# A change to a kernel

A Trainium2 kernel in raw Bass. Each change is traced through the code before it is run; then its result is given, and at the end why.

## The inputs

From the reference program:

~~~python
D_MODEL = 2048
BATCH = 1
SEQ = 128
DEPTH = 1
DEC_BATCH = 1
DEC_SEQ = 512
PAST_LEN = 256
GRID_W = 64
Q_BLOCK = 128
ROPE_THETA = 10000.0
EPS = 1e-6
H_A = 8
DK_A = 64
DV_A = 2 * DK_A
H_B = 8
KV_B = 2
DH_B = 128
G_B = H_B // KV_B
A_Q = H_A * 2 * DK_A
A_K = H_A * 2 * DK_A
A_V = H_A * DV_A
A_G = H_A * DV_A
B_Q = H_B * DH_B
B_K = KV_B * DH_B
B_V = KV_B * DH_B
B_G = H_B * DH_B
D_IN = A_Q + A_K + A_V + A_G + B_Q + B_K + B_V + B_G
D_MIX = A_V + B_Q
SPLIT_POINTS = [int(s) for s in np.cumsum([A_Q, A_K, A_V, A_G, B_Q, B_K, B_V])]
kernel_name = "hymba_diff_gqa_diffusion_step"
_drawn_inputs = setup_inputs
def setup_inputs(seed: int = 0) -> dict:
    key = jax.random.key(seed)
    ks = jax.random.split(key, 24)
    f = jnp.float32
    nrm = lambda k, s: jax.random.normal(k, s, f)
    d = D_MODEL
    return {
        "x_prompt": nrm(ks[0], (BATCH, SEQ, d)),
        "x_sample": nrm(ks[1], (DEC_BATCH, DEC_SEQ, d)),
        "cache_diff_k": nrm(ks[2], (DEC_BATCH, DEPTH, PAST_LEN, H_A, 2 * DK_A)),
        "cache_diff_v": nrm(ks[3], (DEC_BATCH, DEPTH, PAST_LEN, H_A, DV_A)),
        "cache_gqa_k": nrm(ks[4], (DEC_BATCH, DEPTH, PAST_LEN, KV_B, DH_B)),
        "cache_gqa_v": nrm(ks[5], (DEC_BATCH, DEPTH, PAST_LEN, KV_B, DH_B)),
        "c": nrm(ks[6], (DEC_BATCH, d)),
        "c_ctx": nrm(ks[7], (d,)),
        "w_ada": nrm(ks[8], (DEPTH, d, 3 * d)) * (0.5 * d ** -0.5),
        "b_ada": nrm(ks[9], (DEPTH, 3 * d)) * 0.02,
        "g_norm": 1.0 + 0.05 * nrm(ks[10], (DEPTH, d)),
        "w_in": nrm(ks[11], (DEPTH, d, D_IN)) * d ** -0.5,
        "lam_q1": nrm(ks[12], (DEPTH, H_A, DK_A)) * 0.1,
        "lam_k1": nrm(ks[13], (DEPTH, H_A, DK_A)) * 0.1,
        "lam_q2": nrm(ks[14], (DEPTH, H_A, DK_A)) * 0.1,
        "lam_k2": nrm(ks[15], (DEPTH, H_A, DK_A)) * 0.1,
        "subln_g": 1.0 + 0.05 * nrm(ks[16], (DEPTH, DV_A)),
        "q_norm_g": 1.0 + 0.05 * nrm(ks[17], (DEPTH, DH_B)),
        "k_norm_g": 1.0 + 0.05 * nrm(ks[18], (DEPTH, DH_B)),
        "w_out": nrm(ks[19], (DEPTH, D_MIX, d)) * D_MIX ** -0.5,
        "g_final": 1.0 + 0.05 * nrm(ks[20], (d,)),
    }
def setup_inputs(seed=0):
    import zlib
    import numpy as np
    out = dict(_drawn_inputs(seed))
    spreads = {}
    factors = {'cache_diff_k': 2.778,
     'cache_gqa_k': 8.0,
     'cache_gqa_v': 8.0,
     'lam_q1': 6.767,
     'lam_k1': 6.133,
     'lam_q2': 8.0,
     'lam_k2': 8.0,
     'subln_g': 8.0,
     'q_norm_g': 8.0}
    for name, (base, spread) in spreads.items():
        noise = np.random.default_rng([zlib.crc32(name.encode()), seed]).standard_normal(out[name].shape)
        drawn = base * np.exp(spread * noise) if base else spread * noise
        out[name] = __import__('jax').numpy.asarray(drawn.astype(out[name].dtype))
    for name, factor in factors.items():
        out[name] = (out[name] * factor).astype(out[name].dtype)
    return out
~~~

## The kernel

This version passes the check below. Parts that the changes do not touch are left out, as marked.

~~~python
import math
from contextlib import ExitStack
import numpy as np
import concourse.bass as bass
from concourse import mybir
F32 = mybir.dt.float32
F32R = mybir.dt.float32r
ALU = mybir.AluOpType
ACT = mybir.ActivationFunctionType
AX_X = mybir.AxisListType.X
P = 128
D_MODEL = 2048
KT = D_MODEL // P
TILES = 5
LAT = 4
PAST = 2
NKEY = (LAT + PAST) * P
H_A, DK_A = 8, 64
H_B, KV_B, DH = 8, 2, 128
NCOL = 512
LAM_INIT = 0.8 - 0.6 * math.exp(0.0)
EPS = 1e-6
GRID_W = 64
# ... lines 24 to 27 left out
KV_IT = 0
G_IT = 1
D_IT = G_IT + H_B // 2
OUT_IT = D_IT + H_A
OUTS = D_MODEL // NCOL
Y_LEFT = D_MODEL // 2
ITS = OUT_IT + OUTS
RING = 3
W_RING = 4
W_AHEAD = 3
RAW_RING = 2
# ... lines 39 to 56 stand in the diff
OPEN = 4
FIRST_TILES, LATER_TILES = (0, 1, 2), (3, 4)
OPEN_UNITS = [(q, t) for tiles in (FIRST_TILES, LATER_TILES) for q in range(OPEN) for t in tiles]
OPEN_Z = [(SEG_OF[q], t) for q, t in OPEN_UNITS if q % 2]
def seg_start(q):
# ... lines 62 to 66 left out
def chore_step(it, s):
    return s - SPLIT_K if it == G_IT else s
def z_turn(it, t):
    return TILES * (it + PARTS) + t + 1
# ... lines 71 to 148 left out
for _k in range(KT):
    _it, _s = G_IT + 1 + _k // len(GATE_EARLY), GATE_EARLY[_k % len(GATE_EARLY)]
    GATE_SUMS[(_it, _s)] = (0, [_k])
    if _k + 1 < KT:
        GATE_LOADS[divmod(KT * _it + _s + 1, KT)] = [(0, _k + 1)]
GATE_LOADS[(G_IT + 1, 1)] = [(0, 0)]
GATE_SUM_AT[(D_IT + 1, 0)] = GATE_ROWS_AT[(D_IT + 1, 0)] = GATE_OUT_AT[(D_IT + 1, 3)] = 0
for _cc in range(1, OUTS):
    _it = OUT_IT + _cc
    for _i, (_p, _s) in enumerate(GATE_PLACES[_cc]):
        GATE_SUMS[(OUT_IT + _p, _s)] = (_cc, [2 * _i, 2 * _i + 1])
# ... lines 160 to 181 stand in the diff
        first[key] = len(place)
        for b in banks:
            place.append((b, used[b]))
            used[b] += 1
    take("VEC", [2])
    def block(c):
        take(("ADA", c), [c % 2])
        take(("COLS", c), [c % 2])
    for i in range(len(FIRST_TILES) * HT_GROUPS):
        take(("HT", i), [RING + i % TILES])
    for i, (g, t) in enumerate((g, t) for g in range(HT_GROUPS) for t in LATER_TILES):
        take(("HT", HT_GROUPS * t + g), [(RING + 3, RING + 4, 2)[i % 3]])
    for c in range(BLOCKS):
        block(c)
    b = 0
    for it in range(ITS):
# ... lines 198 to 210 left out
TURN, PLACE = count_turns()
HT_USES = [sum(PLACE[TURN[("HT", i)]][0] == RING + t for i in range(TILES * HT_GROUPS)) for t in range(TILES)]
def build(nc, x_prompt, x_sample, cache_diff_k, cache_diff_v, cache_gqa_k, cache_gqa_v, c, c_ctx, w_ada,
# ... lines 214 to 253 left out
    cs_t, e = place("cs_t", [P, 32], F32, e)
# ... lines 255 to 274 left out
    x_sb, e = place("x_sb", [P, TILES, D_MODEL], F32, r2)
# ... lines 276 to 294 left out
    gate_acc1, e0 = place("gate_acc1", [P, 2, NCOL], F32, e0)
# ... lines 296 to 298 left out
    gate_b, _ = place("gate_b", [P, 2, NCOL], F32, rs0)
# ... lines 300 to 304 left out
    ada_rows = new("ada_rows", [P, 512])
    vec = new("vec", [P, 96])
    cs = new("cs", [P, 32])
    mod_a = new("mod_a", [P, KT, 2])
    mod_b = new("mod_b", [P, KT, 2])
    lam = new("lam", [P, 4, H_A])
    small = new("small", [P, 6, TILES, 2])
    stat = new("stat", [P, 2, 16])
# ... lines 313 to 318 stand in the diff
        banks = ring + [z_ps[:, t, :] for t in range(TILES)]
        def sem(name):
            return ctx.enter_context(nc.semaphore(name))
        x_in = [sem(f"x_in{t}") for t in range(TILES)]
        vec_in, lam_in, rope_in, norm_in = sem("vec_in"), sem("lam_in"), sem("rope_in"), sem("norm_in")
        ada_in = [sem(f"ada_in{b}") for b in range(ADA_RING)]
        raw_in = [sem(f"raw_in{b}") for b in range(RAW_RING)]
        raw_first = [sem(f"raw_first{b}") for b in range(RAW_RING)]
# ... lines 327 to 332 stand in the diff
        w_hi_done, w_lo_done = sem("w_hi_done"), sem("w_lo_done")
        tile_done, z_full, z_free = sem("tile_done"), sem("z_full"), sem("z_free")
        bank_full = [sem(f"bank_full{b}") for b in range(RING + TILES)]
        bank_free = [sem(f"bank_free{b}") for b in range(RING + TILES)]
        act_chain, dve_chain, pool_chain = sem("act_chain"), sem("dve_chain"), sem("pool_chain")
        kv_in = sem("kv_in")
        qk_ready = sem("qk_ready")
        qk_hi_done = sem("qk_hi_done")
        v_hi_done, v_lo_done = sem("v_hi_done"), sem("v_lo_done")
        sq_ready, zr_ready, zn_ready = sem("sq_ready"), sem("zr_ready"), sem("zn_ready")
        g_exp, g_one, g_inv, g_ready = sem("g_exp"), sem("g_one"), sem("g_inv"), sem("g_ready")
        tail_done, max_ready, exp_done, p_ready = sem("tail_done"), sem("max_ready"), sem("exp_done"), sem("p_ready")
        pt_hi_done = sem("pt_hi_done")
        o_part, o_sq, o_rstd, og_ready = sem("o_part"), sem("o_sq"), sem("o_rstd"), sem("og_ready")
        gr_ready = sem("gr_ready")
        row_out, row_in = ([sem(f"row_{w}{b}") for b in range(2)] for w in ("out", "in"))
        o_hi_done, o_lo_done = sem("o_hi_done"), sem("o_lo_done")
        state_out = sem("state_out")
        lam_ready = sem("lam_ready")
        gate0_in, gate_in = sem("gate0_in"), [sem(f"gate_in{b}") for b in range(2)]
        gate_summed, gate_bias, gate_out = sem("gate_summed"), sem("gate_bias"), sem("gate_out")
        sel_set = sem("sel_set")
        gate_b_in, x_add_in, gf_in = sem("gate_b_in"), sem("x_add_in"), sem("gf_in")
        y_add, y_sq, y_weighted, y_rstd = sem("y_add"), sem("y_sq"), sem("y_weighted"), sem("y_rstd")
        y_left, y_right, y_out = sem("y_left"), sem("y_right"), sem("y_out")
        def wait_full(eng, n):
            b, i = PLACE[n]
            eng.wait_ge(bank_full[b], i + 1)
        def wait_free(eng, n):
            b, i = PLACE[n]
            eng.wait_ge(bank_free[b], i + 1)
        def RB(n):
            return banks[PLACE[n][0]]
        def free_sem(n):
            return bank_free[PLACE[n][0]]
# ... lines 368 to 375 left out
        def linker(eng, s):
            n = [0]
            def link(ins):
                n[0] += 1
                ins.then_inc(s, 1)
                eng.wait_ge(s, n[0])
# ... lines 382 to 448 left out
        def ada_slot(m):
            c_, _ = ada_place(m)
            ks = 8 // ADA_TILES[c_]
            return ada_raw[:, m % ADA_RING, :].rearrange("p (k u n) -> p k u n", k=ks, u=2), ks
        def load_w(eng, j):
# ... lines 454 to 463 left out
            if it == KV_IT:
                for u in range(2):
                    eng.dma_start(dst[:, u, :], w_v[:, s + u, KB0:KB0 + NCOL]).then_inc(landed, 16)
# ... lines 467 to 471 left out
            else:
                c0 = NCOL * (it - OUT_IT)
                for u in range(2):
                    eng.dma_start(dst[:, u, :], wo_v[:, MIX[s + u], c0:c0 + NCOL]).then_inc(landed, 16)
        def h_copies(eng_copy, eng, t, odd):
            for g in range(odd, HT_GROUPS, 2):
                h_copy(eng_copy, eng, t, g)
        def h_copy(eng_copy, eng, t, g):
            per = KT // HT_GROUPS
            n = TURN[("HT", HT_GROUPS * t + g)]
            wait_full(eng, n)
            eng_copy(xn_t[:, per * g:per * (g + 1), P * t:P * (t + 1)],
                     RB(n)[:, :].rearrange("p (k q) -> p k q", k=per)).then_inc(free_sem(n), 1)
        @block.sync
        def _(sp):
            def load_ada(n):
                m = n - ADA_RING
                if m >= 0:
                    c_, e = ada_place(m)
                    if e == ADA_LOADS[c_] - 1:
                        wait_full(sp, TURN[("ADA", c_)])
# ... lines 493 to 495 left out
                dst, ks = ada_slot(n)
# ... lines 497 to 501 left out
            def load_x(t):
                src = x_prompt[0] if t == 0 else xs_v[:, t - 1, :]
                sp.dma_start(x_sb[:, t, :], src).then_inc(x_in[t], 16)
# ... lines 505 to 524 left out
        def _(pe):
# ... lines 526 to 532 left out
            def split_matmul(out, hi_l, lo_l, hi_r, lo_r, start=True, stop=True):
                pe.matmul(out, hi_l, hi_r, start=start, stop=False)
                pe.matmul(out, hi_l, lo_r, start=False, stop=False)
                return pe.matmul(out, lo_l, hi_r, start=False, stop=stop)
            pe.wait_ge(id_set, 2)
# ... lines 538 to 557 stand in the diff
                    filled(ins, n)
            def columns(c_):
                n = TURN[("COLS", c_)]
# ... lines 561 to 567 stand in the diff
                pe.wait_ge(x_hat, t + 1)
                n = TURN[("HT", HT_GROUPS * t + g)]
                bank = claim(n)
                for u in range(KT // HT_GROUPS):
                    kt = KT // HT_GROUPS * g + u
                    ins = pe.transpose(bank[:, P * u:P * (u + 1)], x_sb[:, t, P * kt:P * (kt + 1)], ident[:, :])
                filled(ins, n)
            def input_pieces(q, t):
                for kind, c_, e in ADA_PIECES.get(TILES * q + t, []):
                    if kind == "ADA":
                        modulation(c_, e)
                    else:
                        columns(c_)
            def project_tile(q, t):
                (_, k0, k1), s, b = SEGMENTS[SEG_OF[q]], ORDER[q][1], q % W_RING
                tok = slice(P * t, P * (t + 1))
                return split_matmul(z_ps[:, t, :], xt_hi[:, s, tok], xt_lo[:, s, tok], w_hi[:, b, :],
                                    w_lo[:, b, :], start=(s == k0), stop=(s == k1 - 1))
# ... lines 586 to 606 left out
            def step_qk(a, part):
# ... lines 608 to 613 left out
                bank = claim(n)
# ... lines 615 to 630 left out
            def s_pair(n, t, tails):
                q0 = P * (t - 1) if t else LAT * P
                rows = [slice(DK_A * c_, DK_A * (c_ + 1)) for c_ in range(2)]
# ... lines 634 to 660 left out
            def step_s(a, t, part):
# ... lines 662 to 668 left out
                if t == 0:
                    c_, k0, kn, q0 = part, NKEY, P, LAT * P
                else:
                    (c_, u), q0 = divmod(part, 2), P * (t - 1)
                    k0, kn = ((0, 512), (512, NKEY - 512))[u]
# ... lines 674 to 676 left out
            def step_t(a, t, part):
# ... lines 678 to 680 left out
                bank = claim(turn)
# ... lines 682 to 685 left out
            def step_v(a, t):
# ... lines 687 to 690 left out
                bank = claim(n)
# ... lines 692 to 707 left out
            def step_gt(a, t):
                n = TURN[("GT", a, t)]
                pe.wait_ge(gr_ready, n_step(a, t) + 1)
                bank = claim(n)
# ... lines 712 to 714 left out
            def step_o(a, part):
# ... lines 716 to 718 left out
                bank = claim(n)
# ... lines 720 to 722 left out
            def step_gate(cc):
                n = TURN[("GATE", cc)]
                bank = claim(n)
# ... lines 726 to 728 left out
                for r in range(2):
                    for j in range(4):
                        ins = pe.matmul(bank[32 * j:32 * j + 2, 0:P], gate_sel[:, r, :], acc[:, r, P * j:P * (j + 1)],
                                        start=(r == 0), stop=(r == 1))
                filled(ins, n)
            def open_unit(u):
# ... lines 735 to 737 left out
                if it == KV_IT:
                    pe.wait_ge(h_lo, s + 1 + (2 if t in LATER_TILES else 0))
                if q == 0:
                    pe.wait_ge(bank_free[RING + t], HT_USES[t])
                elif seg_start(q):
                    pe.wait_ge(z_free, z_count(SEG_OF[q] - 1, t))
                ins = project_tile(q, t)
                if seg_end(q):
# ... lines 746 to 753 stand in the diff
                for g in range(HT_GROUPS):
                    h_transposes(t, g)
            for e in range(ADA_LOADS[0]):
                modulation(0, e)
            columns(0)
            for u in range(OPEN * len(FIRST_TILES)):
                open_unit(u)
            for g in range(HT_GROUPS):
# ... lines 762 to 768 stand in the diff
                pieces = pieces_at(it, s)
                def between(t):
                    input_pieces(q, t)
                    for kind, a, tile, part in pieces[t]:
# ... lines 773 to 794 left out
        def _(act):
            link = linker(act, act_chain)
            def copy(out, in_, **kw):
                return act.activation(out, in_, ACT.Copy, **kw)
            act.dma_start(vec_rows[0:16, :], c[0].rearrange("(k q) -> k q", q=P)).then_inc(vec_in, 16)
# ... lines 800 to 824 stand in the diff
            def modulate_first(kt):
                act.wait_ge(mod_ready, 1)
                if kt == 0:
                    for i in (2, 1):
                        wait_free(act, TURN[("HT", len(FIRST_TILES) * HT_GROUPS - i)])
                modulated(kt, slice(P, P * len(FIRST_TILES)), 0)
# ... lines 831 to 842 stand in the diff
            def split_w(kg):
                j = kg // 2
                if j < RAW_RING:
                    act.wait_ge(raw_in[j], 32)
# ... lines 847 to 852 left out
                copy(w_hi[:, kg % W_RING, :], w_raw[:, j % RAW_RING, kg % 2, :]).then_inc(w_hi_done, 1)
            def z_part(g, t):
                act.wait_ge(z_full, z_count(g, t))
                copy(part_of(SEGMENTS[g][0])[:, t, :], z_ps[:, t, :]).then_inc(z_free, 1)
            def z_out(it, t):
                act.wait_ge(z_full, z_turn(it, t))
                copy(zs[:, t, :], z_ps[:, t, :]).then_inc(z_free, 1)
            def v_hi(a):
# ... lines 861 to 864 left out
                if g == "D":
                    copy(v_f[:, 0:TILES, :], zs[:, :, 2 * DH:3 * DH]).then_inc(v_lo_done, 1)
                    act.wait_ge(kv_in, KV_LOADED[a])
                    copy(v_f[:, TILES:, :], kv_raw[:, 1, :, 0:DH]).then_inc(v_lo_done, 1)
                    return
                for c_ in range(N_VH[a]):
                    v0 = (2 * DH if g == "D" else 2 * DH + DH * c_)
                    copy(v_hl[c_][:, 0:TILES, 0:DH], zs[:, :, v0:v0 + DH]).then_inc(v_hi_done, 1)
                act.wait_ge(kv_in, KV_LOADED[a])
                for c_ in range(N_VH[a]):
                    copy(v_hl[c_][:, TILES:, 0:DH], kv_raw[:, 1, :, DH * c_:DH * (c_ + 1)]).then_inc(v_hi_done, 1)
            def gate_exp(a):
# ... lines 877 to 881 left out
                act.activation(sg[:, :, 0:w], zs[:, :, NCOL - w:NCOL], ACT.Exp, scale=-1.0).then_inc(g_exp, 1)
            def qk_his(a):
                for n, col, w, hi, _, _ in qk_parts(a):
                    wait_full(act, n)
                    copy(hi, RB(n)[:, col:col + w]).then_inc(qk_hi_done, 1)
            def scores_out(a, t):
# ... lines 888 to 890 left out
                if group_kind(a) == "D":
                    for c_ in range(2):
                        wait_full(act, n + c_)
                        kn = 512 if t else P
                        copy(s_sb[:, t % 2, c_, 0:kn], RB(n + c_)[:, 0:kn],
                             scale=DK_A ** -0.5).then_inc(free_sem(n + c_), 1)
                    if t:
                        wait_full(act, n + 2)
                        copy(s_sb[:, t % 2, :, 512:NKEY], RB(n + 2)[:, :].rearrange("p (c k) -> p c k", c=2),
                             scale=DK_A ** -0.5).then_inc(free_sem(n + 2), 1)
                    return
                for c_ in range(2):
                    for k0, kn in [(0, P)] if t == 0 else [(0, 512), (512, 256)]:
                        wait_full(act, n)
                        copy(s_sb[:, t % 2, c_, k0:k0 + kn], RB(n)[:, 0:kn],
                             scale=stat[:, 1, 2 * t + c_:2 * t + c_ + 1]).then_inc(free_sem(n), 1)
# ... lines 907 to 915 left out
            def pt_his(a, t):
                for n, c_, j0, w, col, _ in t_parts(a, t):
                    wait_full(act, n)
                    keys = slice(P * j0, P * (j0 + w))
                    if group_kind(a) == "D":
                        copy(pt_f[:, keys], RB(n)[:, col:col + P * w]).then_inc(free_sem(n), 1)
                    else:
                        copy(pt_hi[c_][:, keys], RB(n)[:, col:col + P * w]).then_inc(pt_hi_done, 1)
            def o_low(a, t):
# ... lines 925 to 932 left out
                if group_kind(a) == "D":
                    copy(o_sum[:, t % 2, 0:DH], RB(n)[:, 0:DH]).then_inc(free_sem(n), 1)
# ... lines 935 to 945 left out
            def rows_out(a):
                n = TURN[("O", a, 0)]
                for c_ in range(heads(a)):
                    r = before(ROW_DONE, a) + c_
                    if r < N_SPILL:
                        if a > G_IT:
                            act.wait_ge(row_out[c_], 16 * (a - G_IT))
# ... lines 953 to 955 left out
                        copy(row_st[:, c_, P:], RB(n)[:, 0:LAT * P]).then_inc(free_sem(n), 1)
                        wait_full(act, n + 1)
                        copy(row_st[:, c_, 0:P], RB(n + 1)[:, 0:P]).then_inc(free_sem(n + 1), 1)
                    else:
                        wait_tile(act, KT * OUT_IT - 1)
                        wait_full(act, n)
                        copy(xt_hi[:, r, P:], RB(n)[:, 0:LAT * P]).then_inc(o_hi_done, 1)
                        wait_full(act, n + 1)
                        copy(xt_hi[:, r, 0:P], RB(n + 1)[:, 0:P]).then_inc(o_hi_done, 1)
                    n += 2
            def row_hi(r):
                act.wait_ge(row_in[r % 2], 16 * (r // 2 + 1))
                wait_tile(act, KT * (OUT_IT - 1) + r)
                copy(xt_hi[:, r, :], row_st[:, r % 2, :]).then_inc(o_hi_done, 1)
            def squares(m):
# ... lines 971 to 974 left out
                act.activation(y_junk[:, :], y_sb[:, t, NCOL * cc:NCOL * (cc + 1)], ACT.Square,
                               accum_out=ssq[:, t, cc:cc + 1]).then_inc(y_sq, 1)
            def final_scale(t):
                cols = y_sb[:, t, 0:Y_LEFT]
                act.wait_ge(y_rstd, t + 1)
                if t == 0:
                    act.wait_ge(y_weighted, OUTS - 1)
                copy(cols, cols, scale=stat[:, 1, t:t + 1]).then_inc(y_left, 1)
            modulation_rows(0)
            for kg in range(2):
# ... lines 985 to 1011 stand in the diff
                old, late = late, steps_at(it, s)
                kg = q + W_AHEAD
                if seg_start(q) and SEG_OF[q] - 1 in COPIED:
                    z_part(SEG_OF[q] - 1, TILES - 1)
                if s == 0 and G_IT + 1 < it <= OUT_IT:
                    z_out(it - 1, TILES - 1)
                if kg < ITS * KT:
                    split_w(kg)
                if q in MOD_AT:
# ... lines 1021 to 1027 stand in the diff
                    v_hi(it - 1)
                    gate_exp(it - 1)
                if v_first(late):
                    o_low(*late[0][1:])
                for kind, a, t in late:
# ... lines 1033 to 1059 left out
                if seg_end(q) and SEG_OF[q] in COPIED:
# ... lines 1061 to 1071 left out
                    final_scale(t - 1)
            final_scale(TILES - 1)
            act.wait_ge(y_right, TILES)
            act.dma_start(y_sample[0, P * (LAT - 1):P * LAT, Y_LEFT:], y_sb[:, TILES - 1, Y_LEFT:]).then_inc(y_out, 16)
# ... lines 1076 to 1126 stand in the diff
                    link(dve.tensor_tensor(lam_raw[i][:, 0, :], lam_raw[i][:, 0, :], lam_raw[i][:, 1, :], ALU.mult))
                for i in range(2):
                    ins = dve.tensor_reduce(lam[:, i, :], lam_raw[i][:, 0, :].rearrange("p (h d) -> p h d", h=H_A), AX_X,
                                            ALU.add)
                    if i:
                        ins.then_inc(lam_ready, 1)
                    else:
                        link(ins)
                dve.wait_ge(lam_ready, 2)
                link(dve.tensor_tensor(lam[:, 0, :], lam[:, 3, :], lam[:, 2, :], ALU.subtract))
                link(dve.tensor_scalar(lam[:, 1, :], lam[:, 0, :], -LAM_INIT, None, ALU.add))
            def weigh_norm():
                dve.wait_ge(norm_in, 48)
                link(dve.tensor_scalar(norms[:, 0, :], norms[:, 0, :], 1.0 - LAM_INIT, None, ALU.mult))
            def split_tokens(kt, tok, mods, n):
                dve.wait_ge(h_mod, mods)
                dve.tensor_copy(xt_hi[:, kt, tok], row_st[:, kt % 2, tok]).then_inc(h_hi, 1)
# ... lines 1144 to 1150 left out
            def split_h(kt):
                split_tokens(kt, slice(None), 2 * kt + 4, kt + 3)
# ... lines 1153 to 1169 left out
            def norm_reduce(a):
                if group_kind(a) != "D":
                    ss = stat[:, 0, 0:10].rearrange("p (t c) -> p t c", c=2)
                    dve.tensor_reduce(ss, (sq_k if a == KV_IT else sq_q)[:, :, :].rearrange("p t (c d) -> p t c d", c=2), AX_X,
                                      ALU.add).then_inc(sq_ready, 1)
            def rotate(a):
                g = group_kind(a)
                if g != "D":
# ... lines 1178 to 1183 left out
                    dve.tensor_tensor(z2, z2, w.unsqueeze(1).unsqueeze(1).broadcast_to([P, TILES, 2, DH]),
                                      ALU.mult).then_inc(zn_ready, 1)
# ... lines 1186 to 1197 left out
                dve.tensor_tensor(x2, tmp[2], tmp[3], ALU.add).then_inc(qk_ready, 1)
# ... lines 1199 to 1216 left out
            def qk_los(a):
                q0 = sum(QKP[:a])
                turns = [part[0] for part in qk_parts(a)]
                for n, col, w, hi, lo, last in qk_parts(a):
                    dve.wait_ge(qk_hi_done, q0 + max(i for i, m in enumerate(turns) if m == n) + 1)
                    ins = dve.tensor_tensor(lo, RB(n)[:, col:col + w], hi.bitcast(F32), ALU.subtract)
                    if last:
                        ins.then_inc(free_sem(n), 1)
# ... lines 1225 to 1231 left out
            def combine(a, t):
# ... lines 1233 to 1244 left out
                dve.scalar_tensor_tensor(e1, e2, fac[:, b, 0:1], e1, ALU.mult, ALU.add).then_inc(p_ready, 1)
            def pt_los(a, t):
# ... lines 1247 to 1249 left out
                for n, c_, j0, w, col, last in t_parts(a, t):
                    dve.wait_ge(pt_hi_done, PT_BEFORE[(a, t)] + max(i for i, m in enumerate(turns) if m == n) + 1)
# ... lines 1252 to 1254 left out
                    if last:
                        ins.then_inc(free_sem(n), 1)
            def o_high(a, t):
# ... lines 1258 to 1264 left out
                dve.tensor_tensor(o, RB(n)[:, 0:2 * DH * h].rearrange("p (c u d) -> p c u d", c=h, u=2)[:, :, 0, :],
                                  o, ALU.add).then_inc(free_sem(n), 1)
            def gate_scale(a, t):
# ... lines 1268 to 1272 left out
                dve.tensor_tensor(of_t, of_t, rden[:, t, :].unsqueeze(2).broadcast_to([P, 2, DH]),
                                  ALU.mult).then_inc(gr_ready, 1)
            def gated_turned(a, t):
# ... lines 1276 to 1278 left out
                if t == 0 and a > G_IT:
                    for c_ in range(2):
                        dve.wait_ge(row_out[c_], 16 * (a - G_IT))
                dve.tensor_tensor(row_st[:, :, P * t:P * (t + 1)], o_sum[:, t % 2, :].rearrange("p (c q) -> p c q", c=2),
                                  RB(n)[:, 0:2 * P].rearrange("p (c q) -> p c q", c=2), ALU.mult).then_inc(free_sem(n), 1)
            def gated(a, t):
# ... lines 1285 to 1291 left out
                dve.scalar_tensor_tensor(og[:, t, 0:DH], o_sum[:, t % 2, 0:DH], rstd[:, t, 1:2], sg[:, t, 0:DH], ALU.mult,
                                         ALU.mult).then_inc(og_ready, 1)
            def rows_lo(a):
                n = TURN[("O", a, 0)]
                for c_ in range(heads(a)):
                    r = before(ROW_DONE, a) + c_
                    if r >= N_SPILL:
                        for u, tok in enumerate((slice(P, None), slice(0, P))):
# ... lines 1300 to 1303 left out
                            ins.then_inc(free_sem(n + u), 1)
# ... lines 1305 to 1309 left out
            def gate_rows_out(cc):
                n = TURN[("GATE", cc)]
                cols = slice(P * cc, P * (cc + 1))
                dve.wait_ge(gate_bias, 128)
                wait_full(dve, n)
                for j in range(4):
                    rows = slice(32 * j, 32 * j + 2)
                    ins = dve.tensor_tensor(ada_rows[rows, cols], RB(n)[rows, 0:P], ada_rows[rows, cols], ALU.add)
                ins.then_inc(free_sem(n), 1)
            def gated_y(cc, t):
                dve.wait_ge(z_full, z_turn(OUT_IT + cc, t))
                cols = y_sb[:, t, NCOL * cc:NCOL * (cc + 1)]
                dve.tensor_tensor(cols, z_ps[:, t, :], gate_b[:, 0 if t else 1, :], ALU.mult).then_inc(z_free, 1)
            def add_x(cc, t):
                cols = y_sb[:, t, NCOL * cc:NCOL * (cc + 1)]
                dve.wait_ge(z_free, z_turn(OUT_IT + cc, t))
                dve.tensor_tensor(cols, cols, x_add[:, t, :], ALU.add).then_inc(y_add, 1)
            def weight_y(cc):
                dve.wait_ge(gf_in, 16)
                dve.wait_ge(y_sq, TILES * (cc + 1))
                cols = slice(NCOL * cc, NCOL * (cc + 1))
                dve.tensor_tensor(y_sb[:, :, cols], y_sb[:, :, cols],
                                  gf_b[:, cols].unsqueeze(1).broadcast_to([P, TILES, NCOL]),
                                  ALU.mult).then_inc(y_weighted, 1)
            def finish_y(t):
# ... lines 1335 to 1337 left out
                cols = slice(NCOL * (OUTS - 1), NCOL * OUTS)
                dve.scalar_tensor_tensor(y_sb[:, t, cols], y_sb[:, t, cols], stat[:, 1, t:t + 1], gf_b[:, cols],
                                         ALU.mult, ALU.mult).then_inc(y_right, 1)
            def gate_sums(cc, ks):
                for k in ks:
                    acc = gate_acc1 if cc else gate_acc0
                    if cc:
                        g = gate_unit(cc, k)
                        dve.wait_ge(gate_in[g % 2], 16 * (g // 2 + 1))
                        src = gate_raw1[:, g % 2, k % 4, :]
                    else:
                        dve.wait_ge(gate0_in, 16 * (k + 1))
                        src = gate_raw0[:, :]
# ... lines 1351 to 1354 left out
                    for r in range(2):
                        weight = cs[:, KT * r + k:KT * r + k + 1]
                        if k == 0:
                            ins = dve.tensor_scalar(acc[:, r, :], src, weight, None, ALU.mult)
                        else:
                            ins = dve.scalar_tensor_tensor(acc[:, r, :], src, weight, acc[:, r, :], ALU.mult, ALU.add)
                    ins.then_inc(gate_summed, 1)
            modulation_rows(0)
            modulation_columns(0)
            split_w(0)
            split_first(0)
# ... lines 1366 to 1385 stand in the diff
                kg = q + W_AHEAD
                if seg_start(q) and SEG_OF[q] - 1 in ADDED + LAST_ADDED:
                    z_add(SEG_OF[q] - 1, TILES - 1)
                if it > OUT_IT and s == 0:
# ... lines 1390 to 1396 left out
                if kg < ITS * KT:
# ... lines 1398 to 1400 left out
                if q in MOD_AT:
                    modulation_rows(MOD_AT[q])
                    modulation_columns(MOD_AT[q])
                if q in H_AT:
# ... lines 1405 to 1411 stand in the diff
                    o_high(*late[0][1:])
                for kind, a, t in late:
                    if kind == "T":
                        pt_los(a, t)
# ... lines 1416 to 1419 left out
                first = s == 0 or it == OUT_IT and s == KT - 2
                if first:
# ... lines 1422 to 1474 left out
        def _(pool):
            link = linker(pool, pool_chain)
# ... lines 1477 to 1484 left out
            for t in range(TILES):
                pool.wait_ge(x_sq, t + 1)
                inv_root(stat[:, 1, t:t + 1], stat[:, 0, t:t + 1], 1, D_MODEL).then_inc(x_rstd, 1)
            for j in range(2, EARLY_PAIRS):
                load_w(pool, j)
                if j == 5:
                    for i, v_ in enumerate((subln_g, q_norm_g, k_norm_g)):
                        pool.dma_start(norms[:, i, :], v_.broadcast_to([P, DH])).then_inc(norm_in, 16)
                    pool.dma_start(rope_a[:, :, :, :], ropes_a).then_inc(rope_in, 16)
                    pool.dma_start(rope_b[:, :, :, :], ropes_b).then_inc(rope_in, 16)
            def load_lambda():
                wait_full(pool, TURN[("ADA", BLOCKS - 1)])
# ... lines 1497 to 1500 left out
            def load_kv(a):
# ... lines 1502 to 1511 left out
                else:
                    pool.wait_ge(x_hat, TILES)
                    for i in (2, 1):
                        wait_full(pool, TURN[("HT", TILES * HT_GROUPS - i)])
                for u, src in enumerate((dk_v, dv_v) if g == "D" else (gk_v, gv_v)):
                    if g == "D":
                        pool.dma_start(kv_raw[:, u, :, 0:DH], src[:, :, a - D_IT, :]).then_inc(kv_in, 16)
                    else:
                        pool.dma_start(kv_raw[:, u].rearrange("p j (h d) -> p j h d", h=2), src).then_inc(kv_in, 16)
# ... lines 1521 to 1530 left out
            def gate_one(a):
                pool.wait_ge(g_exp, attn_groups_before(a) + 1)
                w = DH * heads(a)
                pool.tensor_scalar(sg[:, :, 0:w], sg[:, :, 0:w], 1.0, None, ALU.add).then_inc(g_one, 1)
# ... lines 1535 to 1542 left out
            def o_root(a, t):
# ... lines 1544 to 1547 left out
                pool.tensor_tensor(rstd[:, t, 1:2], rstd[:, t, 0:1], rden[:, t, 0:1],
                                   ALU.mult).then_inc(o_rstd, 1)
# ... lines 1550 to 1568 left out
            def load_out_operands(cc):
# ... lines 1570 to 1576 left out
                cols = slice(NCOL * cc, NCOL * (cc + 1))
                pool.dma_start(x_add[:, 0, :], x_prompt[0, :, cols]).then_inc(x_add_in, 16)
                pool.dma_start(x_add[:, 1:, :], xs_v[:, :, cols]).then_inc(x_add_in, 16)
# ... lines 1580 to 1586 left out
            def load_gate(cc, q):
                c0 = 2 * D_MODEL + NCOL * cc
                if cc == 0:
                    if q:
                        pool.wait_ge(gate_summed, q)
                    else:
# ... lines 1593 to 1595 left out
                        pool.wait_ge(z_free, z_turn(G_IT, TILES - 1))
                    pool.dma_start(gate_raw0[:, :], ada_p[:, q, c0:c0 + NCOL]).then_inc(gate0_in, 16)
# ... lines 1598 to 1692 left out
def rope_table(rot_dim):
# ... lines 1694 to 1697 left out
    rows = (token // GRID_W).astype(np.float32)[:, None] * inv_freq
    cols = (token % GRID_W).astype(np.float32)[:, None] * inv_freq
# ... lines 1700 to 1702 left out
def kernel(**inputs):
# ... lines 1704 to 1711 left out
    for name, a in arrays.items():
        args.append(nc.dram_tensor(name, a.shape, mybir.dt.from_np(a.dtype), kind="ExternalInput").ap())
    for i, shape in enumerate(_OUTS):
        args.append(nc.dram_tensor(f"out_{i}_dram", shape, F32, kind="ExternalOutput").ap())
# ... lines 1716 to 1718 left out
~~~

## The check

Each version is built for the chip and then run in the instruction-level simulator with its race detector on. The run must end, and the outputs must be finite and agree with the reference within bounds. A version can fail by a data race, a semaphore race, a deadlock, NaN or inf, wrong values, a read of memory that it has not written, or a refusal by the build. The simulator fills memory that was never written with NaN and refuses most reads of bytes that still belong to an earlier tile. The race detector takes semaphore waits and drains, with what follows from them, as order. Queue order serves between TensorE's matmuls and transposes, except in the row-tile case below; on another engine it does not order a compute instruction's write after an earlier compute instruction's read, whatever the distance. It also counts as data races, when nothing orders them, two engines on one PSUM bank and 32-partition quadrant, reads included; two matmuls from different row tiles of one tiling mode into one bank and quadrant; and two Pool instructions in which different Q7 cores both read or both write the same 16 partitions, the cores being counted from each operand's start partition. A wait on an engine's compute instruction covers its earlier compute instructions. Most reads of SBUF or PSUM bytes last written under another tensor's name are refused, padding included.

## Change 1, to the kernel above

~~~diff
--- before.py
+++ after.py
@@ -39,18 +39,19 @@
 ADA_RING = 6
 GATE_EARLY = [9, 11, 13, 15]
 GATE_LATE = [1, 2, 3, 4, 5, 7, 8, 9]
-ADA_TILES = [2, 4, 4, 4, 2]
+ADA_TILES = [2, 2, 4, 4, 4]
 BLOCKS = len(ADA_TILES)
 ADA_FIRST = [sum(ADA_TILES[:c]) for c in range(BLOCKS)]
 ADA_LOADS = [2 * n for n in ADA_TILES]
 ADA_LOAD0 = [sum(ADA_LOADS[:c]) for c in range(BLOCKS)]
 HT_GROUPS = 4
 KV_QK_STEP = 13
-SPLIT_K = 6
-SEGMENTS = [(KV_IT, 0, 2), (G_IT, 0, 2), (KV_IT, 2, SPLIT_K), (G_IT, 2, SPLIT_K), (KV_IT, SPLIT_K, KT), (G_IT, SPLIT_K, KT)]
+SPLIT_K = 8
+RANGES = [(0, 2), (2, 4), (4, SPLIT_K), (SPLIT_K, KT)]
+SEGMENTS = [(it, k0, k1) for k0, k1 in RANGES for it in (KV_IT, G_IT)]
 SEGMENTS += [(it, 0, KT) for it in range(G_IT + 1, ITS)]
-PARTS = 4
-COPIED, ADDED, LAST_ADDED = (0, 1), (2, 3), (4, 5)
+PARTS = len(SEGMENTS) - ITS
+COPIED, ADDED, LAST_ADDED = (0, 1), (2, 3, 4, 5), (6, 7)
 ORDER = [(it, s) for it, k0, k1 in SEGMENTS for s in range(k0, k1)]
 SEG_OF = [g for g, (it, k0, k1) in enumerate(SEGMENTS) for s in range(k0, k1)]
 EARLY_PAIRS = (SPLIT_K + KT) // 2
@@ -160,22 +161,21 @@
     for _q, (_p, _s) in enumerate(GATE_LOAD_AT[_cc]):
         GATE_LOADS.setdefault((OUT_IT + _p, _s), []).append((_cc, _q))
     GATE_SUM_AT[(_it, GATE_OUT[_cc])] = GATE_ROWS_AT[(_it, GATE_OUT[_cc])] = GATE_OUT_AT[(_it, GATE_OUT[_cc] + 1)] = _cc
-def ada_slots(c):
-    return [TILES * OPEN + 13 * (ADA_LOAD0[c] - ADA_LOAD0[2] + e) // 4 for e in range(ADA_LOADS[c])]
-OPEN_ADA = {5: [0], 8: [1], 11: [2], 13: [5], 15: [6], 16: [7]}
-OPEN_HT_ADA = {1: 3, 3: 4}
-OPEN_COLS = 18
+ADA_SLOTS = {2: [20, 22, 25, 29, 32, 35], 3: [38 + 4 * e for e in range(8)], 4: [70 + 3 * e for e in range(8)]}
+OPEN_ADA = {5: [(1, 0)], 9: [(1, 1)], 11: [(1, 2)], 15: [(2, 0)], 18: [(2, 1)]}
+OPEN_HT_ADA = {2: (1, 3)}
+OPEN_COLS = 13
 ADA_PIECES, MOD_AT = {}, {}
-for _c in range(2, BLOCKS):
-    for _e, _i in enumerate(ada_slots(_c)):
-        ADA_PIECES.setdefault(_i, []).append(("ADA", _c, _e))
-    ADA_PIECES.setdefault(ada_slots(_c)[-1] + 2, []).append(("COLS", _c, 0))
-    MOD_AT[ada_slots(_c)[-1] // TILES] = _c
-H_AT, _q = {}, OPEN - 1
-for _k in range(2, KT):
+for _c, _slots in ADA_SLOTS.items():
+    for _e, _i in enumerate(_slots):
+        ADA_PIECES.setdefault(_i, []).append(("ADA", _c, _e + ADA_LOADS[_c] - len(_slots)))
+    ADA_PIECES.setdefault(_slots[-1] + (1 if _c == 2 else 2), []).append(("COLS", _c, 0))
+    MOD_AT[_slots[-1] // TILES] = _c
+H_AT, _q = {}, 0
+for _k in range(ADA_FIRST[2], KT):
+    _c = max(c for c in range(BLOCKS) if ADA_FIRST[c] <= _k)
+    _q = max([_q + 1] + [q for q, c in MOD_AT.items() if c == _c])
     H_AT[_q] = _k
-    _c = max(c for c in range(BLOCKS) if ADA_FIRST[c] <= min(_k + 1, KT - 1))
-    _q = max([_q + 1] + [q for q, c in MOD_AT.items() if c == _c])
 def count_turns():
     first, place, used = {}, [], [0] * (RING + TILES)
     def take(key, banks):
@@ -313,6 +313,7 @@
     half = new("half", [P, 16])
     ssq = new("ssq", [P, TILES, 4])
     nmax, den, rden, fac, ms, rstd = (small[:, i] for i in range(6))
+    mod_sum = small[:, :, :, :].rearrange("p a t c -> p (a t c)")
     with ExitStack() as ctx:
         z_ps = ctx.enter_context(nc.psum_tensor("z_ps", [P, TILES, NCOL], F32))
         ring = [ctx.enter_context(nc.psum_tensor(f"ring{b}", [P, 512], F32)) for b in range(RING)]
@@ -327,6 +328,7 @@
         ada_used = sem("ada_used")
         id_set = sem("id_set")
         mod_rows = sem("mod_rows")
+        ring_set = sem("ring_set")
         cs_step, cs_ready, mod_ready = sem("cs_step"), sem("cs_ready"), sem("mod_ready")
         x_sq, x_rstd, x_hat = sem("x_sq"), sem("x_rstd"), sem("x_hat")
         h_mod, h_hi, h_lo = sem("h_mod"), sem("h_hi"), sem("h_lo")
@@ -538,20 +540,23 @@
             pe.wait_ge(vec_in, 64)
             n = TURN["VEC"]
             filled(pe.transpose(claim(n)[:, 0:96], vec_rows[:, :], ident[0:96, 0:96]), n)
-            pe.wait_ge(cs_ready, 1)
             csv = cs[:, :].rearrange("p (r k) -> p k r", r=2)
             def modulation(c_, e):
                 m = ADA_LOAD0[c_] + e
                 n = TURN[("ADA", c_)]
+                if (c_, e) == (0, 0):
+                    pe.wait_ge(ring_set, 2)
+                    pe.wait_ge(cs_ready, 1)
                 bank = claim(n) if e == 0 else RB(n)
                 pe.wait_ge(ada_in[m % ADA_RING], 32 * (m // ADA_RING + 1))
                 src, ks = ada_slot(m)
-                w = P * ADA_TILES[c_] // 2
-                for k in range(ks):
-                    for j in range(4):
-                        ins = pe.matmul(bank[32 * j:32 * j + 2, 0:w], csv[:, ks * e + k, :],
-                                        src[:, k, 1 - j // 2, w * (j % 2):w * (j % 2 + 1)],
-                                        start=(e == 0 and k == 0), stop=(e == ADA_LOADS[c_] - 1 and k == ks - 1))
+                for j in range(4):
+                    if ks == 4:
+                        k, cols = j, src[:, j, :, :].rearrange("p u n -> p (u n)")
+                    else:
+                        k, cols = j // 2, src[:, j // 2, j % 2, :]
+                    ins = pe.matmul(bank[32 * j:32 * j + 2, :], csv[:, ks * e + k, :], cols,
+                                    start=(e == 0), stop=(e == ADA_LOADS[c_] - 1))
                 if e < ADA_LOADS[c_] - 1:
                     ins.then_inc(ada_used, 1)
                 else:
@@ -561,7 +566,7 @@
                 wait_free(pe, TURN[("ADA", c_)])
                 pe.wait_ge(mod_rows, c_ + 1)
                 bank = claim(n)
-                for h in range(ADA_TILES[c_] // 2):
+                for h in range(NCOL // P):
                     ins = pe.transpose(bank[:, P * h:P * (h + 1)], ada_rows[:, P * h:P * (h + 1)], ident[:, :])
                 filled(ins, n)
             def h_transposes(t, g):
@@ -746,8 +751,8 @@
                     ins.then_inc(z_full, 1)
                 elif t == TILES - 1:
                     ins.then_inc(tile_done, 1)
-                for e in OPEN_ADA.get(u, []):
-                    modulation(1, e)
+                for c_, e in OPEN_ADA.get(u, []):
+                    modulation(c_, e)
                 if u == OPEN_COLS:
                     columns(1)
             for t in FIRST_TILES:
@@ -762,7 +767,7 @@
                 for t in LATER_TILES:
                     h_transposes(t, g)
                 if g in OPEN_HT_ADA:
-                    modulation(1, OPEN_HT_ADA[g])
+                    modulation(*OPEN_HT_ADA[g])
             for u in range(OPEN * len(FIRST_TILES), OPEN * TILES):
                 open_unit(u)
             for q, (it, s) in list(enumerate(ORDER[:-W_RING]))[OPEN:]:
@@ -800,25 +805,23 @@
             act.dma_start(vec_rows[16:32, :], c_ctx.rearrange("(k q) -> k q", q=P)).then_inc(vec_in, 16)
             act.dma_start(vec_rows[32:48, :], g_norm[0].rearrange("(k q) -> k q", q=P)).then_inc(vec_in, 16)
             act.dma_start(vec_rows[48:96, :], b_ada[0].rearrange("(k q) -> k q", q=P)).then_inc(vec_in, 16)
-            wait_free(act, TURN["VEC"])
-            act.activation(cs_t[:, :], vec[:, 0:32], ACT.Exp, scale=-1.0).then_inc(cs_step, 1)
             def x_squares(t):
                 act.wait_ge(x_in[t], 16)
                 if t:
                     act.wait_ge(x_sq, t)
                 act.activation(x_junk[:, :], x_sb[:, t, :], ACT.Square, accum_out=stat[:, 0, t:t + 1]).then_inc(x_sq, 1)
-            for t in FIRST_TILES:
-                x_squares(t)
-                if t:
-                    h_copies(copy, act, t - 1, 0)
-            h_copies(copy, act, FIRST_TILES[-1], 0)
+            x_squares(0)
+            x_squares(1)
+            wait_free(act, TURN["VEC"])
+            act.activation(cs_t[:, :], vec[:, 0:32], ACT.Exp, scale=-1.0).then_inc(cs_step, 1)
+            h_copies(copy, act, 0, 0)
+            x_squares(2)
+            h_copies(copy, act, 1, 0)
+            h_copies(copy, act, 2, 0)
             def modulation_rows(c_):
                 n = TURN[("ADA", c_)]
                 wait_full(act, n)
-                for j in (2, 3):
-                    rows, w = slice(32 * j, 32 * j + 2), P * ADA_TILES[c_] // 2
-                    ins = copy(ada_rows[rows, 0:w], RB(n)[rows, 0:w])
-                ins.then_inc(mod_rows, 1)
+                copy(ada_rows[:, 256:], RB(n)[:, 256:]).then_inc(mod_rows, 1)
             def modulated(kt, tok, r):
                 act.activation(row_st[:, kt % 2, tok], xn_t[:, kt, tok], ACT.Identity,
                                bias=mod_b[:, kt, r:r + 1], scale=mod_a[:, kt, r:r + 1]).then_inc(h_mod, 1)
@@ -831,12 +834,15 @@
                 modulated(kt, slice(0, P), 1)
             def modulate_later(kt):
                 if kt == 0:
-                    for i in (2, 1):
-                        wait_free(act, TURN[("HT", TILES * HT_GROUPS - i)])
+                    for t in LATER_TILES:
+                        wait_free(act, TURN[("HT", HT_GROUPS * t)])
                 modulated(kt, slice(P * len(FIRST_TILES), None), 0)
             def modulate(kt):
                 if kt in ADA_FIRST:
                     act.wait_ge(mod_ready, ADA_FIRST.index(kt) + 1)
+                if kt == ADA_FIRST[2]:
+                    for i in (2, 1):
+                        wait_free(act, TURN[("HT", TILES * HT_GROUPS - i)])
                 act.wait_ge(h_lo, kt + 1)
                 modulated(kt, slice(P, None), 0)
                 modulated(kt, slice(0, P), 1)
@@ -985,27 +991,29 @@
                 split_w(kg)
             modulate_first(0)
             modulate_first(1)
-            x_squares(LATER_TILES[0])
+            x_squares(3)
             for kg in range(2, OPEN):
                 split_w(kg)
             for t in FIRST_TILES:
                 z_part(0, t)
-            x_squares(LATER_TILES[1])
+            x_squares(4)
             for t in FIRST_TILES:
                 z_part(1, t)
-            for g in (0, 2):
-                for t in LATER_TILES:
-                    h_copy(copy, act, t, g)
+            for t in LATER_TILES:
+                h_copy(copy, act, t, 0)
             modulate_later(0)
             modulate_later(1)
+            for t in LATER_TILES:
+                h_copy(copy, act, t, 2)
+            modulation_rows(1)
             split_w(OPEN)
             for t in LATER_TILES:
                 z_part(0, t)
             split_w(OPEN + 1)
-            modulation_rows(1)
+            modulate(2)
             split_w(OPEN + 2)
             z_part(1, LATER_TILES[0])
-            modulate(2)
+            modulate(3)
             late = []
             for q, (it, s) in list(enumerate(ORDER))[OPEN:]:
                 c_step = chore_step(it, s)
@@ -1021,7 +1029,7 @@
                     modulation_rows(MOD_AT[q])
                 if q in H_AT:
                     modulate(H_AT[q])
-                if it == G_IT and s == KT - 5:
+                if it == G_IT and s == KT - 4:
                     act.wait_ge(lam_ready, 1)
                     act.activation(lam[:, 2:4, :], lam[:, 0:2, :], ACT.Exp).then_inc(lam_ready, 1)
                 if c_step == 1 and 0 < it <= OUT_IT:
@@ -1076,51 +1084,49 @@
         @block.vector
         def _(dve):
             link = linker(dve, dve_chain)
-            link(dve.memset(ada_rows[:, :], 0.0))
+            for b in range(2):
+                dve.memset(ring[b][:, :], 0.0).then_inc(ring_set, 1)
+            def modulation_rows(c_):
+                n = TURN[("ADA", c_)]
+                wait_full(dve, n)
+                dve.tensor_copy(ada_rows[:, 0:256], RB(n)[:, 0:256]).then_inc(free_sem(n), 1)
+            def modulation_columns(c_):
+                n = TURN[("COLS", c_)]
+                wait_full(dve, n)
+                kts, k0 = ADA_TILES[c_], ADA_FIRST[c_]
+                if kts == 2:
+                    rows = RB(n)[:, :].rearrange("p (i j q) -> p i q j", i=4, j=4)
+                    ins = dve.tensor_reduce(mod_sum[:, 0:8].rearrange("p (i r) -> p i r", i=4), rows[:, :, 0:2, :], AX_X, ALU.add)
+                else:
+                    rows = RB(n)[:, :].rearrange("p (i k u q) -> p u i q k", i=4, k=2, u=2)
+                    for u in range(2):
+                        ins = dve.tensor_reduce(mod_sum[:, 8 * u:8 * u + 8].rearrange("p (i r) -> p i r", i=4), rows[:, u, :, 0:2, :],
+                                                AX_X, ALU.add)
+                link(ins)
+                shift, scale = (mod_sum[:, 2 * kts * u:2 * kts * (u + 1)].rearrange("p (i r) -> p i r", i=kts) for u in range(2))
+                def vec_of(first):
+                    return vec[:, first + k0:first + k0 + kts].unsqueeze(2).broadcast_to([P, kts, 2])
+                of_a, of_b = mod_a[:, k0:k0 + kts, :], mod_b[:, k0:k0 + kts, :]
+                link(dve.scalar_tensor_tensor(of_a, scale, 1.0, vec_of(48 + KT), ALU.add, ALU.add))
+                dve.tensor_tensor(of_b, shift, vec_of(48), ALU.add).then_inc(free_sem(n), 1)
+                dve.tensor_tensor(of_a, of_a, vec_of(32), ALU.mult).then_inc(mod_ready, 1)
+            def x_scale(t):
+                dve.wait_ge(x_rstd, t + 1)
+                dve.tensor_scalar(x_sb[:, t, :], x_sb[:, t, :], stat[:, 1, t:t + 1], None, ALU.mult).then_inc(x_hat, 1)
+            x_scale(0)
             n = TURN["VEC"]
             wait_full(dve, n)
             dve.tensor_copy(vec[:, :], RB(n)[:, 0:96]).then_inc(free_sem(n), 1)
+            x_scale(1)
             wait_free(dve, n)
             dve.wait_ge(cs_step, 1)
             link(dve.tensor_scalar(cs[:, :], cs_t[:, :], 1.0, None, ALU.add))
             link(dve.reciprocal(cs_t[:, :], cs[:, :]))
             dve.tensor_tensor(cs[:, :], vec[:, 0:32], cs_t[:, :], ALU.mult).then_inc(cs_ready, 1)
-            def modulation_rows(c_):
-                n = TURN[("ADA", c_)]
-                wait_full(dve, n)
-                for j in range(2):
-                    rows, w = slice(32 * j, 32 * j + 2), P * ADA_TILES[c_] // 2
-                    ins = dve.tensor_copy(ada_rows[rows, 0:w], RB(n)[rows, 0:w])
-                ins.then_inc(free_sem(n), 1)
-            def modulation_columns(c_):
-                n = TURN[("COLS", c_)]
-                wait_full(dve, n)
-                kts = ADA_TILES[c_]
-                k0, halves = ADA_FIRST[c_], kts // 2
-                cols = RB(n)[:, 0:P * halves].rearrange("p (h j q) -> p h j q", h=halves, j=4)
-                def tiles_of(mod, h):
-                    return mod[:, k0:k0 + kts, :].rearrange("p (j h) r -> p h j r", j=2)[:, h]
-                def vec_of(first, h):
-                    of_h = vec[:, first + k0:first + k0 + kts].rearrange("p (j h) -> p h j", j=2)[:, h]
-                    return of_h.unsqueeze(2).broadcast_to([P, 2, 2])
-                for h in range(halves):
-                    ins = dve.scalar_tensor_tensor(tiles_of(mod_a, h), cols[:, h, 0:2, 0:2], 1.0, vec_of(48 + KT, h),
-                                                   ALU.add, ALU.add)
-                link(ins)
-                for h in range(halves):
-                    ins = dve.tensor_tensor(tiles_of(mod_b, h), cols[:, h, 2:4, 0:2], vec_of(48, h), ALU.add)
-                ins.then_inc(free_sem(n), 1)
-                for h in range(halves):
-                    ins = dve.tensor_tensor(tiles_of(mod_a, h), tiles_of(mod_a, h), vec_of(32, h), ALU.mult)
-                ins.then_inc(mod_ready, 1)
-            def x_scale(t):
-                dve.wait_ge(x_rstd, t + 1)
-                dve.tensor_scalar(x_sb[:, t, :], x_sb[:, t, :], stat[:, 1, t:t + 1], None, ALU.mult).then_inc(x_hat, 1)
-            for t in FIRST_TILES:
-                x_scale(t)
-                if t:
-                    h_copies(dve.tensor_copy, dve, t - 1, 1)
-            h_copies(dve.tensor_copy, dve, FIRST_TILES[-1], 1)
+            h_copies(dve.tensor_copy, dve, 0, 1)
+            x_scale(2)
+            h_copies(dve.tensor_copy, dve, 1, 1)
+            h_copies(dve.tensor_copy, dve, 2, 1)
             def minus_lambda():
                 dve.wait_ge(lam_in, 64)
                 for i in range(2):
@@ -1366,20 +1372,22 @@
             split_w(1)
             split_first(1)
             split_w(2)
-            x_scale(LATER_TILES[0])
+            x_scale(3)
             split_w(3)
-            x_scale(LATER_TILES[1])
-            for g in (1, 3):
-                for t in LATER_TILES:
-                    h_copy(dve.tensor_copy, dve, t, g)
+            x_scale(4)
+            for t in LATER_TILES:
+                h_copy(dve.tensor_copy, dve, t, 1)
             split_later(0)
             split_later(1)
+            for t in LATER_TILES:
+                h_copy(dve.tensor_copy, dve, t, 3)
+            modulation_rows(1)
+            modulation_columns(1)
             split_w(OPEN)
             split_w(OPEN + 1)
-            modulation_rows(1)
+            split_h(2)
             split_w(OPEN + 2)
-            modulation_columns(1)
-            split_h(2)
+            split_h(3)
             late = []
             for q, (it, s) in list(enumerate(ORDER))[OPEN:]:
                 c_step = chore_step(it, s)
@@ -1405,7 +1413,7 @@
                     split_h(H_AT[q])
                 if it == 0 and s == KT - 1:
                     weigh_norm()
-                if it == G_IT and s == KT - 5:
+                if it == G_IT and s == KT - 4:
                     minus_lambda()
                 old, late = late, steps_at(it, s)
                 if v_first(late):
~~~

### Trace

1. Hunks in order.
- Constants: `ADA_TILES` [2,2,4,4,4], `SPLIT_K` 8, eight early segments, `PARTS` 6, `ADDED` (2..5), `LAST_ADDED` (6,7).
- Schedules: `ADA_SLOTS`, `OPEN_ADA`, `OPEN_HT_ADA`, `OPEN_COLS`, `MOD_AT`, `H_AT`.
- `mod_sum`, a view of `small`; semaphore `ring_set`.
- PE `modulation`: waits moved, four 512-wide matmuls into `bank[32j:32j+2, :]`; `columns` always four transposes.
- PE callers take `(c_, e)`.
- ACT: exp moved; `modulation_rows` copies `RB(n)[:, 256:]` on all partitions; HT waits moved; prologue reordered; lambda step KT-4.
- DVE: memset of `ada_rows` replaced by memsets of ring 0, 1; `modulation_rows` copies `RB(n)[:, 0:256]`; `modulation_columns` reduces into `mod_sum`; prologue reordered; lambda step KT-4.

2. Constants. `ADA_FIRST` = [0,2,4,8,12], `ADA_LOADS` = [4,4,8,8,8], `ADA_LOAD0` = [0,4,8,16,24]. ITS = 13+4 = 17; segments 8+15 = 23; `PARTS` = 6 (old 21−17 = 4, matching the old constant). `z_turn(1,t)` = 5·7+t+1 is segment 7, G_IT's last. ORDER: q0-1 KV k0-1, q2-3 G, q4-5 KV k2-3, q6-7 G, q8-11 KV k4-7, q12-15 G, q16-23 KV k8-15, q24-31 G. `EARLY_PAIRS` = 12, old 11; the old layout has 2·16/2 = 16 pairs in the first two iterations, so its meaning sits in left-out lines.

3. Are both copies of one ADA bank ordered? TURN ("ADA", c) lies in bank c % 2, `ring0` or `ring1`, one 512-fp32 bank each.
- ACT: `wait_full(act, n)`, then `copy(ada_rows[:, 256:], RB(n)[:, 256:]).then_inc(mod_rows, 1)`.
- DVE: `wait_full(dve, n)`, then `dve.tensor_copy(ada_rows[:, 0:256], RB(n)[:, 0:256]).then_inc(free_sem(n), 1)`.
Both read partitions 0–127, so all four quadrants of the same bank. The old code split by partition: DVE rows 0-1 and 32-33 (quadrants 0, 1), ACT rows 64-65 and 96-97 (quadrants 2, 3). The new code splits by column. The Trainium skill, page "PSUM — Partial Sum Buffer", states that a ScalarE read with a VectorE read on one bank and quadrant collides even at disjoint columns, and the check counts such a pair as a data race.

4. Does any other wait order the pair for c=0? Both wait on `bank_full[0] >= 1`.
- ACT before its copy waits on `x_in`, `x_sq`, `wait_free(act, TURN["VEC"])` (DVE's `vec` copy) and HT fulls from PE. HT fulls cover `x_hat` up to 3, so DVE's `x_scale(2)`. The ADA full covers `ring_set` and `cs_ready`. All of these precede DVE's `modulation_rows(0)`; DVE's increment goes to `bank_free[0]`, on which ACT does not wait here.
- DVE before its copy waits on `x_rstd` (Pool, after `x_sq` up to 3, covering ACT's `x_squares(2)`), `cs_step`, HT fulls. HT turns 5.. reuse banks RING+i%5, so fulls may cover ACT's `h_copies`. All precede ACT's `modulation_rows(0)`. `mod_rows` is waited on only by PE in `columns`.
- The diff prints both functions whole: ACT's ends at `def modulated`, DVE's at `def modulation_columns`. Line 983 calls ACT's `modulation_rows(0)` directly; DVE's call follows definitions only.
Neither read happens before the other. The pair on `ring0` is unordered on every schedule: a bank conflict.

5. Could the build refuse first?
- Matmul output `bank[32j:32j+2, :]` is 512 fp32, one bank, start partitions 0/32/64/96 as before. For ks=4, `src[:, j]` is u=2 × n=256, contiguous, 512. For ks=2, `src[:, j//2, j%2, :]` is 512 if a slot holds 2048 elements: old w=256 in two halves gives n=512. Consistent.
- `start=(e == 0)` per quadrant, one group per quadrant, so no group clears another's bits.
- `rows[:, :, 0:2, :]` is [P,4,2,4], reduced along X to [P,4,2]; one PSUM input. For kts=4, (i k u q) = 4·2·2·q = 512 gives q=32; `rows[:, u, :, 0:2, :]` is [P,4,2,2]. Legal shapes.
- `dve.memset` of fp32 PSUM is a 4-byte write. `small` holds 60 columns; `mod_sum` uses 16.
No printed operand calls for refusal; no space grows.

6. Unwritten reads. Full-bank copies read partitions the matmuls never write; the memsets of `ring[0]`, `ring[1]` write them, and PE waits `ring_set >= 2` before the first ADA matmul. Both increments come from DVE. `ada_rows` is fully written by the two copies before `columns`, which waits on `wait_free(ADA)` and `mod_rows >= c_+1`. This also covers the removed memset. Later blocks find the COLS transposes in the spare partitions; after the next transpose these land in columns q≥2, which the reduce skips.

7. Deadlock before the race? PE: VEC transpose, HT transposes for t=0,1,2, then `modulation(0,0)`. DVE `x_scale(0)` needs `x_sq` 1; ACT `x_squares(0)`, `(1)` need only loads. DVE copies `vec`, ACT exp follows, DVE raises `cs_ready`. HT turns 0-3 fill banks 3-6, turn 4 bank 7; turn 5 needs turn 0 freed by ACT's `h_copies(0,0)`, reached after exp; turn 6 needs turn 1 from DVE after `cs_ready`. `x_scale(2)` follows ACT's `x_squares(2)`. Turn 8 needs `x_hat` 3 and turn 3 freed, both available. No cycle; `modulation(0, 0..3)` runs and step 4's pair is reached. The body of `claim` and the SP load order are left out.

8. Values. kts=2: quadrant j holds the partial for k = 4e+j over (u n); transpose block i covers columns 128i; summing over j gives blocks 0-1 shift, 2-3 scale, matching `shift, scale` if u=0 is shift (old: j=2,3 used u=0 and fed `mod_b`). kts=4: j=(k,u), sum over k per u. Correct. `mod_sum` read follows `link(ins)`. The next block's reduce overwrites `mod_sum` after waiting on a COLS full, later than the earlier reads via PE chains.

9. Later schedule. `MOD_AT` = {7:2, 13:3, 18:4}; block 2 loads 0,1 in OPEN, 2..7 at slots 20-35; COLS at 36, 68, 93. `H_AT`: k4..7 at q 7..10, k8 at 13, k9-11 at 14-16, k12 at 18, k13-15 at 19-21. PE needs k4 at q8, k8 at q16, k12 at q20, k15 at q23: each produced earlier. In the opening ACT `modulation_rows(1)` needs `modulation(1,2)` at u=11 and `(1,3)` at g=2, which precede u=12, so no cycle appears. The same two-engine read repeats for c=1..4.

10. Weighing. The column split of the ADA bank between ACT and DVE, found in steps 3-4, leaves two reads of `ring0` in all quadrants with no order, certain on every schedule and met at block 0, before any later fault. No refusal or deadlock precedes it in the printed lines. The forecast is a data race by PSUM bank conflict.

Verdict before the run: it fails with a data race (chance of passing: 3 in 100).

### Result

The version failed with a data race.

~~~text
PsumBankConflict: PSUM bank conflict (core 0): Activation READ(ring0) and the earlier DVE READ(ring0) both use PSUM bank 5, partitions 0-31, and nothing orders them: the earlier instruction is DVE instruction #16 and engine Activation is only synchronized with DVE instructions through #12.
Prior Instruction I-10586 : DVE TensorCopy wait:S[bank_full0]>=1 out=[dt.float32@ada_rows_102_set:[[512, 128], [1, 256]]] in=[dt.float32@ring0_set:[[512, 128], [1, 256]]]  update:S[bank_free0]++1
Current Instruction I-8043 : ACT Activation wait:S[bank_full0]>=1 out=[dt.float32@ada_rows_102_set+256:[[512, 128], [1, 256]]] in=[dt.float32@ring0_set+256:[[512, 128], [1, 256]], 0, 1, 0] func=ActivationFunctionType.Copy  update:S[mod_rows]++1
~~~

## Trying a fix

Steps 3 and 4 found it. For c=0 the DVE copy of columns 0 to 255 (instruction #16) and Activation's copy from column 256 share bank 5, and Activation is synchronized only through #12. A repair that keeps the column split must order the two reads for every block. DVE can wait on `mod_rows`, so `free_sem(n)` then follows both.

~~~diff
--- before.py
+++ after.py
@@ -1090,4 +1090,5 @@
                 n = TURN[("ADA", c_)]
                 wait_full(dve, n)
+                dve.wait_ge(mod_rows, c_ + 1)
                 dve.tensor_copy(ada_rows[:, 0:256], RB(n)[:, 0:256]).then_inc(free_sem(n), 1)
             def modulation_columns(c_):
~~~

Only Activation raises `mod_rows`, once per block in order, so count `c_ + 1` names the copy that must finish first. Deadlock is the new risk: before its `modulation_rows(c_)` Activation needs only DVE work that stands earlier, in both openings and in the loop, where `split_w` precedes both calls. The larger risk is a second fault behind the first, in the eight segments, `EARLY_PAIRS` or the left-out load lines, none of which the stopped run reached. Chance of passing: 77 in 100.

The patched version passed the check.

The pass confirms that DVE's wait on `mod_rows` orders the two reads in all five blocks, deadlock-free, in the simulator; the patched version was not run on a chip. The patch cures the fault and keeps the column split, but gives up any overlap of the two copies. The forecast's "none of which the stopped run reached" is unsupported: `SEGMENTS` and `EARLY_PAIRS` already shaped the built program. Its loop argument partly rests on left-out lines.

## Why change 1 failed

The rule comes from the check and from the Trainium skill, page "PSUM — Partial Sum Buffer": a ScalarE read and a VectorE read of one bank and quadrant collide even at disjoint columns. The passing kernel split the bank by partition, DVE in quadrants 0 and 1 and ACT in 2 and 3, so its two copies needed no order. On a chip, overlapping reads raise `PSUM_COLLISION` and mostly return wrong data, by that page (not run).

The trace in hindsight. Steps 3 and 4 decided it and hold. Step 7 rested on left-out lines (`claim`, the SP load order); the failing run reached the pair, so no deadlock came earlier. Step 2 left `EARLY_PAIRS` open on unseen lines, step 8 inferred from the old code that u=0 is shift, and step 9 took its schedule as free of cycles without the left-out waits. The patched version leaves those lines alone and keeps every `mod_rows` wait. Its pass settles these doubts, and step 5's legality, for the build and the simulator. Step 9's repeat of the pair for c=1..4 was never reported, since the run stopped at block 0; the added wait orders those blocks too. No second fault showed.

To carry over. When a change re-splits the evacuation of one PSUM bank between ScalarE and VectorE, list the quadrants each read covers. A split by columns over the same partitions leaves both in the same bank and quadrant, and the reads must then be ordered, by a direct wait or by what follows from other waits, whereas a split by 32-partition quadrant needs no such order.
